# A change to a kernel

A Trainium2 kernel in Tile. Each change is traced through the code before it is run; then its result is given, and at the end why.

## The inputs

From the reference program:

~~~python
D_MODEL = 1024
BATCH = 1
SEQ = 2048
DEPTH = 1
N_META = 16
BLOCK = 128
PAD = BLOCK - N_META
HEAD_DIM = 64
SB_HEADS = 8
SB_WIDTH = SB_HEADS * HEAD_DIM
SWA_Q_HEADS = 16
SWA_KV_HEADS = 2
SWA_GROUP = SWA_Q_HEADS // SWA_KV_HEADS
SWA_WIDTH = SWA_Q_HEADS * HEAD_DIM
SWA_KV_WIDTH = SWA_KV_HEADS * HEAD_DIM
WINDOW = 128
ROPE_THETA = 10000.0
RMS_EPS = 1e-6
SPLITS = (SB_WIDTH, SB_WIDTH, SB_WIDTH, SWA_WIDTH, SWA_KV_WIDTH, SWA_KV_WIDTH, SB_WIDTH, SWA_WIDTH, D_MODEL, D_MODEL)
IN_COLS = sum(SPLITS)
kernel_name = "hybrid_stickbreak_swa_sink_gated"
_drawn_inputs = setup_inputs
def setup_inputs(seed: int = 0) -> dict:
    key = jax.random.key(seed)
    ks = jax.random.split(key, 10)
    f32 = jnp.float32
    x = jax.random.normal(ks[0], (BATCH, SEQ, D_MODEL), f32)
    meta_tokens = jax.random.normal(ks[1], (N_META, D_MODEL), f32)
    norm_gain = 1.0 + 0.02 * jax.random.normal(ks[2], (DEPTH, D_MODEL), f32)
    w_in = jax.random.normal(ks[3], (DEPTH, D_MODEL, IN_COLS), f32) * D_MODEL ** -0.5
    w_branch_sb = jax.random.normal(ks[4], (DEPTH, SB_WIDTH, D_MODEL), f32) * SB_WIDTH ** -0.5
    w_branch_swa = jax.random.normal(ks[5], (DEPTH, SWA_WIDTH, D_MODEL), f32) * SWA_WIDTH ** -0.5
    w_out = jax.random.normal(ks[6], (DEPTH, D_MODEL, D_MODEL), f32) * D_MODEL ** -0.5
    attn_sinks = jax.random.normal(ks[7], (DEPTH, SWA_Q_HEADS), f32)
    final_norm_gain = 1.0 + 0.02 * jax.random.normal(ks[8], (D_MODEL,), f32)
    return {"x": x, "meta_tokens": meta_tokens, "norm_gain": norm_gain, "w_in": w_in,
            "w_branch_sb": w_branch_sb, "w_branch_swa": w_branch_swa, "w_out": w_out,
            "attn_sinks": attn_sinks, "final_norm_gain": final_norm_gain}
def setup_inputs(seed=0):
    import zlib
    import numpy as np
    out = dict(_drawn_inputs(seed))
    spreads = {}
    factors = {'meta_tokens': 4.942, 'norm_gain': 8.0, 'attn_sinks': 8.0, 'final_norm_gain': 3.0}
    for name, (base, spread) in spreads.items():
        noise = np.random.default_rng([zlib.crc32(name.encode()), seed]).standard_normal(out[name].shape)
        drawn = base * np.exp(spread * noise) if base else spread * noise
        out[name] = __import__('jax').numpy.asarray(drawn.astype(out[name].dtype))
    for name, factor in factors.items():
        out[name] = (out[name] * factor).astype(out[name].dtype)
    return out
~~~

## The kernel

This version passes the check below. Parts that the changes do not touch are left out, as marked.

~~~python
from contextlib import ExitStack
import concourse.bass as bass
import concourse.tile as tile
from concourse import mybir
from concourse._compat import with_exitstack
F32 = mybir.dt.float32
F32R = mybir.dt.float32r
I32 = mybir.dt.int32
AF = mybir.ActivationFunctionType
ALU = mybir.AluOpType
AX = mybir.AxisListType
PSUM = bass.MemoryType.PSUM
DRAM = bass.MemoryType.DRAM
P = 128
D = 1024
KT = D // P
SEQ = 2048
NM = 16
GT = 512
RW = GT + NM
NB = SEQ // P
EPS = 1e-6
# ... lines 23 to 30 left out
AB = 6
QW = 6.0
C_SBQ, C_SBK, C_SBV, C_SWQ, C_SWK, C_SWV, C_SBZ, C_SWZ, C_GSB, C_GSW = (
# ... lines 34 to 37 left out
def tile_kernel(ctx, tc, x, xt, meta, metat, gain, w_in, w_sb, w_sw, w_out, sinks, fgain,
                cost, sint, ident_c, sel_c, out):
    nc = tc.nc
    V, A, G, T = nc.vector, nc.scalar, nc.gpsimd, nc.tensor
    def DMA(dst, src):
        nc.sync.dma_start(*(t.bitcast(F32) if t.dtype == F32R else t for t in (dst, src)))
    ctx.enter_context(tc.manual_schedule(engines={mybir.EngineType.PE}))
    cp = ctx.enter_context(tc.tile_pool(name="const", bufs=1, side="left"))
    dp = ctx.enter_context(tc.tile_pool(name="dram", bufs=1, space=DRAM))
    pp = ctx.enter_context(tc.tile_pool(name="ps", bufs=1, space=PSUM))
    def ps(tag):
        return pp.tile([P, 512], F32, tag=tag, name="ps_" + tag, bufs={"g": 2, "z": 2, "zm": 1, "t": 2, "o": 1}[tag])
# ... lines 50 to 71 left out
    vd = [[dram(f"vd{p}_{g}", [2, P, 4, P], F32R) for g in range(4)] for p in range(4)]
    zs = [[dram(f"zs{p}_{g}", [P, GT]) for g in range(4)] for p in range(4)]
    zw = [[dram(f"zw{p}_{g}", [P, GT]) for g in range(4)] for p in range(8)]
    gs = [[dram(f"gs{p}_{g}", [P, GT]) for g in range(4)] for p in range(8)]
    gw = [[dram(f"gw{p}_{g}", [P, GT]) for g in range(4)] for p in range(8)]
    od = [[dram(f"od{p}_{g}", [P, GT]) for g in range(4)] for p in range(4)]
    ow = [[dram(f"ow{p}_{g}", [P, GT]) for g in range(4)] for p in range(8)]
    ksv = dram("ksv", [P, 4, P], F32R)
    vsv = dram("vsv", [P, 2 * P], F32R)
    vsplit, hsplit = [False], [True]
    def split(h, l, src):
        if hsplit[0]:
            A.copy(h, src)
        else:
            G.tensor_scalar(h, src, 1.0, 1.0, op0=ALU.mult, op1=ALU.mult)
        (V if vsplit[0] else G).tensor_tensor(l, src, f32(h), op=ALU.subtract)
    def evac_split(h, l, acc, scale=1.0):
        A.activation(h, acc, AF.Copy, scale=scale)
        V.scalar_tensor_tensor(l, acc, scale, f32(h), op0=ALU.mult, op1=ALU.subtract)
    def rsqrt(r, ssq, pool):
        V.tensor_scalar(ssq, ssq, 1.0 / D, EPS, op0=ALU.mult, op1=ALU.add)
        A.activation(r, ssq, AF.Ln)
        A.activation(r, r, AF.Exp, scale=-0.5)
        t = pool.tile([P, 4], F32, tag="nwt", name="nwt", bufs=2)[:r.shape[0], :r.shape[1]]
        V.tensor_tensor(t, r, r, op=ALU.mult)
        V.tensor_tensor(t, t, ssq, op=ALU.mult)
        V.tensor_scalar(t, t, -0.5, 1.5, op0=ALU.mult, op1=ALU.add)
        V.tensor_tensor(r, r, t, op=ALU.mult)
    clock = [0.0]
    def weave(main, side, ratio, credit=0.0):
        for c in main:
            clock[0] += c
            credit = min(credit + c * ratio, 6.0)
            while credit > 0:
                n = next(side, None)
                if n is None:
                    credit = float("-inf")
                    break
                if n == 0:
                    credit = 0.0
                    break
                credit -= n
        return credit
    def chain(*gens):
        for g in gens:
            yield from g
    def drain(*gens):
        for _ in chain(*gens):
            pass
    wp = ctx.enter_context(tc.tile_pool(name="w", bufs=1, side="right"))
    kept = {}
    put_off, ready = [], {}
    def load(c0, w=w_in):
        raw = wp.tile([P, KT, P], F32, tag="raw", name="raw", bufs=2)[:, :w.shape[2], :]
        DMA(raw, w[c0 // P])
        return raw
    def weights(c0, w=w_in, raw=None):
        if c0 in ready:
            return ready.pop(c0)
        n = w.shape[2]
        wh, wl = (wp.tile([P, KT, P], F32R, tag=t, name=t, bufs=3)[:, :n, :] for t in ("wh", "wl"))
        key = w.name, c0
        if key in kept:
            for t, k in zip((wh, wl), kept.pop(key)):
                DMA(t, k)
            return wh, wl
        raw = load(c0, w) if raw is None else raw
        split(wh, wl, raw)
        kept[key] = [dram(f"{t}_{w.name}_{c0}", [P, n, P], F32R) for t in "hl"]
        for t, k in zip((wh, wl), kept[key]):
            if put_off is None:
                DMA(k, t)
            else:
                put_off.append((k, t))
        return wh, wl
    cst = ExitStack()
    def rings():
        lp = cst.enter_context(tc.tile_pool(name="cl", bufs=1, side="left"))
        return lambda dt=F32R: lp.tile([P, GT], dt, tag="L", name="ringl", bufs=32)
    def gated(src, zz, k, g, ring, stg):
# ... lines 152 to 154 left out
        V.tensor_tensor(a, a, b, op=ALU.mult)
        h, l = ring(), ring()
        A.copy(h, a)
        V.tensor_tensor(l, a, f32(h), op=ALU.subtract)
        return h, l
    def finish(ringl, osw, first):
        cp = cst.enter_context(tc.tile_pool(name="wb", bufs=1, side="right"))
        banks = iter(range(1 << 30))
        def bank():
            return ps("gzt"[next(banks) % 3])
        def ringr(dt=F32R):
            return cp.tile([P, GT], dt, tag="R", name="ringr", bufs=32)
        def small(tag, bufs):
            return cp.tile([P, GT], F32, tag=tag, name=tag, bufs=bufs)
        fg = cp.tile([P, D], F32, name="fg")
        DMA(fg, fgain.to_broadcast([P, D]))
        def project(acc, ws, ox):
            nk = len(ox)
            for k in range(nk):
                (wh, wl), (h, l) = ws, ox[k]
# ... lines 175 to 177 left out
        for half, groups in enumerate(halves):
            part, merged, wo = {}, {}, {}
            def out_weights(k, ch):
                raw = small("a", AB)
                DMA(raw, w_out[0, k * P:(k + 1) * P, ch * GT:(ch + 1) * GT])
                h, l = wo[k, ch] = ringr(), ringr()
                A.copy(h, raw)
                V.tensor_tensor(l, raw, f32(h), op=ALU.subtract)
# ... lines 186 to 188 left out
            for d, g in order:
                if d == 4 and g == groups[0]:
                    osb = {(k, g): gated(od, zs, k, g, ringr, lambda: small("a", AB)) for g in groups for k in range(4)}
                if d not in ws_of:
                    ws_of[d] = first if half == d == 0 else weights(d * P, w_sw)
                ws = ws_of[d]
                acc = bank()
                project(acc, ws, [osw[k, g] for k in range(8)])
                gt = small("gt", 3)
                DMA(gt, gw[d][g])
                part[d, g] = ringr(F32)
                V.tensor_tensor(part[d, g], acc, gt, op=ALU.mult)
            for d in range(8):
                ws = weights(d * P, w_sb)
                for g in groups:
                    acc = bank()
                    project(acc, ws, [osb[k, g] for k in range(4)])
                    gt = small("gt", 3)
                    DMA(gt, gs[d][g])
                    V.tensor_tensor(gt, acc, gt, op=ALU.mult)
                    V.tensor_tensor(gt, gt, part[d, g], op=ALU.add)
                    mh, ml = merged[d, g] = ringl(), ringl()
# ... lines 211 to 221 stand in the diff
                            row = g * GT + t * P
                            if ch == 0:
                                res[t] = cp.tile([P, D], F32, tag="xr", name="res", bufs=3)
                                DMA(res[t], x[row:row + P, :])
                            acc = bank()
                            ts = slice(t * P, (t + 1) * P)
                            for k in range(KT):
                                (mh, ml), (wh, wl) = merged[k, g], wo[k, ch]
                                T.matmul(acc, lhsT=mh[:, ts], rhs=wh, start=k == 0, stop=False)
                                T.matmul(acc, lhsT=mh[:, ts], rhs=wl, start=False, stop=False)
                                T.matmul(acc, lhsT=ml[:, ts], rhs=wh, start=False, stop=k == KT - 1)
                            r = res[t][:, cs]
                            V.tensor_tensor(r, acc, r, op=ALU.add)
                            sq = cp.tile([P, GT], mybir.dt.bfloat16, tag="a", name="sq", bufs=AB)
# ... lines 236 to 253 stand in the diff
            osw = osw2
    fst = ExitStack()
    xp = fst.enter_context(tc.tile_pool(name="x", bufs=1, side="right"))
    tp = fst.enter_context(tc.tile_pool(name="tmp", bufs=1, side="right"))
    xh, xl = {}, {}
    def tmp(dt=F32, rows=P):
        return tp.tile([rows, GT], dt, tag="tmp", name="tmp", bufs=7)
# ... lines 261 to 267 stand in the diff
            for f in range(2):
                t = ring_x()
# ... lines 270 to 278 stand in the diff
        acc = ps("t")
# ... lines 280 to 287 stand in the diff
        A.copy(rb, spread(rs, P, 4))
        return rb
    def x_tiles(key, n):
        xh[key] = xp.tile([P, KT, GT], F32R, tag=f"xh{n}", name="xh")
        xl[key] = xp.tile([P, KT, GT], F32R, tag=f"xl{n}", name="xl")
    def normal(g, k, t, rb):
        V.scalar_tensor_tensor(t, t, gn[:, k:k + 1], rb, op0=ALU.mult, op1=ALU.mult)
        A.copy(xh[g][:, k, :], t)
        yield
        V.tensor_tensor(xl[g][:, k, :], t, f32(xh[g][:, k, :]), op=ALU.subtract)
    def prep(g, rs):
        x_tiles(g, g % 2)
        rb = scale_rows(rs)
        for k in range(KT):
            t = ring_x()
            DMA(t, xt[g, k])
            drain(normal(g, k, t, rb))
    def prep_meta(rs):
        t = ring_x()[:, :KT * NM].rearrange("p (k t) -> p k t", k=KT)
        DMA(t, metat.rearrange("(k p) t -> p k t", p=P))
# ... lines 308 to 313 stand in the diff
        wh, wl = w
        for k in range(KT):
            T.matmul(acc, lhsT=wh[:, k, :], rhs=xh[g][:, k, :], start=k == 0, stop=False)
            T.matmul(acc, lhsT=wh[:, k, :], rhs=xl[g][:, k, :], start=False, stop=False)
            T.matmul(acc, lhsT=wl[:, k, :], rhs=xh[g][:, k, :], start=False, stop=k == KT - 1)
            if k < KT - 1 or pm is not None:
                yield 0.65
        if pm is not None:
            gemm_meta(pm, w)
    def gemm_meta(pm, w):
        for k in range(KT):
            for t in w:
                T.matmul(pm[:48, :P], lhsT=mx[:, k, :], rhs=t[:, k, :], start=k == 0 and t is w[0],
                         stop=k == KT - 1 and t is w[1])
    def meta_sum(pm):
        t = tp.tile([NM, P], F32, tag="ms", name="ms", bufs=2)
        A.copy(t, pm[32:48, :P])
        V.tensor_tensor(t, pm[0:NM, :P], t, op=ALU.add)
        return t
    def meta_cols(ms, bank="zm"):
# ... lines 334 to 341 stand in the diff
        yield 0.65
    def sb_k(p):
        def use(g, acc, ms):
            h, l = tmp(F32R), tmp(F32R)
            evac_split(h, l, acc)
            for i, t in enumerate((h, l)):
# ... lines 348 to 354 stand in the diff
                    for i, t in enumerate((h, l)):
                        DMA(kd[p][3][i][:, GT:], t)
                pending.append(later)
        return weights(C_SBK + p * P), use, True
    def sb_q(p):
        def use(g, acc, ms):
            h, l = tmp(F32R), tmp(F32R)
            evac_split(h, l, acc, 0.125)
            DMA(qd[p][g][0], h)
            DMA(qd[p][g][1], l)
        return weights(C_SBQ + p * P), use, False
    def to_rows(acc, hv, lv):
        t = tmp()
        A.copy(t, acc)
        def later():
            tr = ps("zm")
            for i in range(4):
                T.transpose(tr[:, i * P:(i + 1) * P], t[:, i * P:(i + 1) * P], ident)
            evac_split(hv, lv, tr.rearrange("p (b a d) -> p b a d", b=4, a=2))
        return later
    def meta_rows(ms, hv, lv):
# ... lines 376 to 391 stand in the diff
            A.copy(t, acc)
            V.tensor_tensor(d[:, :GT - 1], t[:, 1:], acc[:, :GT - 1], op=ALU.subtract)
            f0 = p % 2 * 8
            A.copy(vf[:, f0 + g % 2 * 4:f0 + g % 2 * 4 + 4], t.rearrange("p (b q) -> p b q", b=4)[:, :, 0])
            def join(nxt):
                V.tensor_tensor(d[:, GT - 1:], nxt, t[:, GT - 1:], op=ALU.subtract)
                if g % 2 == 0:
                    A.copy(vn[:, p:p + 1], t[:, 0:1])
            def rows():
                tr = ps("zm")
                for i in range(4):
                    T.transpose(tr[:, i * P:(i + 1) * P], d[:, i * P:(i + 1) * P], ident)
                vt = tp.tile([P, 4, 2, P], F32R, tag="vt", name="vt", bufs=1)
                evac_split(vt[:, :, :, 0:64], vt[:, :, :, 64:128], tr.rearrange("p (b a d) -> p b a d", b=4, a=2))
                DMA(vd[p][g].rearrange("a p b d -> p b a d"), vt)
            def firsts():
                tr = ps("zm")
                T.transpose(tr[:8, :P], vf[:, f0:f0 + 8], ident)
                vb = tmp(F32R)[:8, :2 * P].rearrange("p (a d) -> p a d", a=2)
                meta_rows(tr[:8, :P], vb[:, :, 0:64], vb[:, :, 64:128])
                DMA(vm[64 + 4 * g:72 + 4 * g, p], vb)
            def meta():
                mc = meta_cols(ms)
                m = tmp()
                mv, md = m[:, :NM + 1], m[:, 32:32 + NM]
                G.memset(mv[:, NM:], 0.0)
                A.copy(mv[:, :NM], mc)
                V.tensor_tensor(md, mv[:, 1:], mv[:, :NM], op=ALU.subtract)
                join(mv[:, 0:1])
                def turned():
                    tr = ps("t")
                    T.transpose(tr[:NM, :P], md, ident)
                    meta_rows(tr[:NM, :P], vm[0:NM, p, :, 0:64], vm[0:NM, p, :, 64:128])
                    A.copy(vm[32:32 + NM, p], f32(vm[0:NM, p]))
                    rows()
                soon.append(turned)
            if ms is None:
# ... lines 429 to 435 stand in the diff
            e = tmp()
            A.activation(e, acc, AF.Sigmoid)
            if silu:
                V.tensor_tensor(e, acc, e, op=ALU.mult)
            DMA(dst[g], e)
        return weights(c0), use, False
    def tiles_by_tile(makes, groups, meta=False):
        for mk in makes:
# ... lines 444 to 458 stand in the diff
        ct = sp.tile([P, 2 * GT], F32, name="ct")
        sn = sp.tile([P, 2 * GT], F32, name="sn")
        DMA(ct, cost[:, groups[0] * GT:(groups[0] + 2) * GT])
        DMA(sn, sint[:, groups[0] * GT:(groups[0] + 2) * GT])
        if half == 0:
            cm = sp.tile([P, NM], F32, name="cm")
            sm = sp.tile([P, NM], F32, name="sm")
            DMA(cm, cost[:, SEQ:])
            DMA(sm, sint[:, SEQ:])
            V.memset(f32(kk[:, :, 8 * P:]), 0.0)
            V.memset(f32(vv[:, 8]), 0.0)
        else:
            DMA(kk[:, :, 8 * P:], ksv)
            DMA(vv[:, 8].rearrange("p a d -> p (a d)"), vsv)
        def rope(acc, c, s, t, u, scale):
            for o in range(0, P, 64):
                A.activation(u[o:o + 32], acc[o + 32:o + 64], AF.Copy, scale=scale)
                A.activation(u[o + 32:o + 64], acc[o:o + 32], AF.Copy, scale=scale)
            V.scalar_tensor_tensor(t, acc, scale, c, op0=ALU.mult, op1=ALU.mult)
            V.tensor_tensor(u, u, s, op=ALU.mult)
            G.tensor_tensor(t, t, u, op=ALU.add)
        def put_k(t, c0, n):
            cs = slice(c0, c0 + n)
            for a in range(2):
                r = slice(64 * a, 64 * a + 64)
                o = slice(64 - 64 * a, 128 - 64 * a)
                for d in (r, o):
                    A.copy(kk[d, 2 * a, cs], t[r])
                for d in (r, o):
                    V.tensor_tensor(kk[d, 2 * a + 1, cs], t[r], f32(kk[r, 2 * a, cs]), op=ALU.subtract)
        def cols(n):
            return slice(n * GT, (n + 1) * GT)
        def sw_k():
            def use(g, acc, ms):
                n = g - groups[0]
                t = tmp()
                rope(acc, ct[:, cols(n)], sn[:, cols(n)], t, tmp(), 1.0)
                put_k(t, n * GT, GT)
                if ms is not None:
                    def later():
                        t, u = (tmp()[:, :NM] for _ in range(2))
                        rope(meta_cols(ms), cm, sm, t, u, 1.0)
                        put_k(t, 8 * P, NM)
                    pending.append(later)
            return weights(C_SWK), use, True
        def sw_v():
            def use(g, acc, ms):
                n = g - groups[0]
                rows = to_rows(acc, vv[:, 4 * n:4 * n + 4, :, 0:64], vv[:, 4 * n:4 * n + 4, :, 64:128])
                def later():
                    rows()
                    if ms is not None:
                        meta_rows(ms, vv[:NM, 8, :, 0:64], vv[:NM, 8, :, 64:128])
                    if half == 0 and n == 0:
                        DMA(ksv, kk[:, :, 0:P])
                        DMA(vsv, vv[:, 0].rearrange("p a d -> p (a d)"))
                pending.append(later)
            return weights(C_SWV), use, True
        qs = {}
        def sw_q(p):
            def use(g, acc, ms):
                n = g - groups[0]
                t = tmp()
                rope(acc, ct[:, cols(n)], sn[:, cols(n)], t, tmp(), 0.125)
                q = sp.tile([P, 2, GT], F32R, tag="q", name="q", bufs=QB)
                for a in range(2):
                    r = slice(64 * a, 64 * a + 64)
                    o = slice(64 - 64 * a, 128 - 64 * a)
                    A.copy(q[r, a, :], t[r])
                    V.tensor_tensor(q[o, a, :], t[r], f32(q[r, a, :]), op=ALU.subtract)
                qs[p, g] = q, clock[0] + QW
            return weights(C_SWQ + p * P), use, False
        def scores(s, g, i, st):
# ... lines 532 to 534 left out
            edge = half == 0 and blk == 7
# ... lines 536 to 538 left out
            for pr in range(2):
                acc = ps("z")
# ... lines 541 to 546 left out
                nk = NM if edge else P
                A.copy(sc[:, 2 * pr:2 * pr + 2, :nk], av[:, :, 1, :nk])
# ... lines 549 to 551 left out
            for hh in range(4):
                A.activation(sc[:, hh, :], sc[:, hh, :], AF.Exp, bias=nm[:, hh:hh + 1], accum_out=den[:, hh:hh + 1])
            V.reciprocal(den, den)
            V.tensor_tensor(sc[:, :, :P], sc[:, :, :P], den.unsqueeze(2).to_broadcast([P, 4, P]), op=ALU.mult)
            st["sc"] = sc
        dv = []
        def differences(b):
            w = tmp().rearrange("p (b a d) -> p b a d", b=2, a=2)
            V.tensor_tensor(w, f32(vv[:, b:b + 2]), f32(vv[:, b + 1:b + 3]), op=ALU.subtract)
            t = tmp()[:, :2 * P].rearrange("p (b a d) -> p b a d", b=2, a=2)
            V.tensor_tensor(t, w[:, :, :, 0:64], w[:, :, :, 64:], op=ALU.add)
            d = ring_x(F32R).rearrange("p (b a d) -> p b a d", b=2, a=2)
            A.copy(d[:, :, :, 0:64], t)
            V.tensor_tensor(d[:, :, :, 64:], t, f32(d[:, :, :, 0:64]), op=ALU.subtract)
            dv.extend([d[:, 0], d[:, 1]])
        def turn(s, g, i, st):
            tr = ps("t")
            for hh in range(4):
                T.transpose(tr[:, hh * P:(hh + 1) * P], st["sc"][:, hh, :P], ident)
            ph, pl, ch, cl = (sp.tile([P, 4, P], F32R, tag=t, name=t, bufs=1) for t in ("ph", "pl", "ch", "cl"))
            evac_split(ph, pl, tr.rearrange("p (a k) -> p a k", a=4))
            for full, cur in ((ph, ch), (pl, cl)):
                G.affine_select(out=cur, in_=f32(full), pattern=[[0, 4], [-1, P]],
                                compare_op=ALU.is_ge, fill=0.0, base=0, channel_multiplier=1)
            st["p"] = (ph, pl, ch, cl)
        def values(s, g, i, st):
# ... lines 578 to 581 left out
            o = ps("o")
            vc, vp = dv[blk][:, kv, :], vv[:, blk + 1, kv, :]
            ph, pl, ch, cl = (t.rearrange("p a k -> p (a k)") for t in st["p"])
            for j, (lv, rp) in enumerate(((vp, ph), (vp, pl), (vc, ch), (vc, cl))):
                T.matmul(o, lhsT=lv, rhs=rp, start=j == 0, stop=j == 3)
            t = tmp(rows=64)
            A.copy(t, o[64:128])
            ov = o[0:64].rearrange("p (b a q) -> p b a q", b=2, a=2)
            tv = t.rearrange("p (b a q) -> p b a q", b=2, a=2)
            for a in range(2):
                V.tensor_tensor(os_[0][64 * a:64 * a + 64, :, i * P:(i + 1) * P],
                                ov[:, :, a, :], tv[:, :, a, :], op=ALU.add)
# ... lines 594 to 616 left out
    def stick(groups, bp):
# ... lines 618 to 625 left out
        def load_kv(h, g):
# ... lines 627 to 630 left out
            for c in range(g, 4):
# ... lines 632 to 634 left out
                cs = slice(c0, c0 + GT + (NM if c == 3 else 0))
                DMA(kt[h][0:64, cs], kd[p][c][0][r])
                DMA(kt[h][64:128, cs], kd[p][c][1][r])
                v = vc[h, c] = bp.tile([P, 4, P], F32R, tag="v", name="vc", bufs=5)
                DMA(v, vd[p][c][a])
        def load_q(h, g):
            p, a = divmod(h, 2)
            r = slice(64 * a, 64 * a + 64)
            q1 = bp.tile([P, GT], F32R, tag="q1", name="q1", bufs=2)
            q2 = bp.tile([P, GT], F32R, tag="q2", name="q2", bufs=2)
# ... lines 645 to 649 left out
        def row(h, g, n, j):
# ... lines 651 to 657 left out
            end = b0 + nb == NB
            w = nb * P + (NM if end and nb < 4 else 0)
            k0 = (b0 - 4 * groups[0]) * P
            own = end and nb == 4
            z = ps("z")
            zm = ps("zm") if own else None
            for t, qt in enumerate(st["q"]):
                lq = qt[:, j * P:(j + 1) * P]
                T.matmul(z[:, :w], lhsT=lq, rhs=kt[h][:, k0:k0 + w], start=t == 0, stop=t == 1)
                if own:
                    T.matmul(zm[:, :NM], lhsT=lq, rhs=kt[h][:, k0 + w:k0 + w + NM], start=t == 0, stop=t == 1)
            r = bp.tile([P, RW], F32, tag="row", name="row", bufs=12)
            A.activation(r[:, :w], z[:, :w], AF.Sigmoid, scale=-1.0)
            if own:
                A.activation(r[:, w:w + NM], zm[:, :NM], AF.Sigmoid, scale=-1.0)
                w += NM
# ... lines 674 to 676 left out
            V.tensor_tensor_scan(r[:, :w], r[:, :w], r[:, :w], last[j] if n else 1.0, op0=ALU.mult, op1=ALU.min)
            last[j] = r[:, w - 1:w]
            rows_of[h, g, n, j] = r
        def turn(h, g, n, i):
            i = 3 - i if n == 0 else i
            nr = i + 1 if n == 0 else 4
            tr = ps("t")
# ... lines 684 to 687 left out
            wh = bp.tile([P, GT], F32R, tag="wh", name="wth", bufs=3)
            wl = bp.tile([P, GT], F32R, tag="wl", name="wtl", bufs=3)
            evac_split(wh[:, :m], wl[:, :m], tr[:, :m])
            av_todo.append((h, g, vc[h, g + n][:, i, :], wh[:, :m], wl[:, :m], n == 0 and i == 3, i == (0 if g == 3 else 3) and g + n == 3))
        def turn_meta(h, g):
            p, a = divmod(h, 2)
            tr = ps("zm")
            for j in range(4):
                T.transpose(tr[:NM, j * P:(j + 1) * P], rows_of[h, g, 3 - g, j][:, GT - P * j:GT - P * j + NM], ident)
            w = wm[g % 2]
            evac_split(w[0:NM], w[32:32 + NM], tr[:NM])
            av_todo.append((h, g, vm[:, p, a, :], w, None, False, False))
        def values():
            h, g, v, wh, wl, first, last = av_todo.pop(0)
            st = state[h, g]
            if first:
                st["o"] = ps("o")
            o = st["o"]
            n = wh.shape[1]
            for r in (wh, wl):
                if r is not None:
                    T.matmul(o[:, :n], lhsT=v, rhs=r, start=first and r is wh, stop=last and r is wl)
            if last:
                p, a = divmod(h, 2)
                t = tmp(rows=64)
                A.copy(t, o[64:128])
                V.tensor_tensor(t, o[0:64], t, op=ALU.add)
                DMA(od[p][g][64 * a:64 * a + 64], t)
            return 0.22 if wl is None else 0.43
        steps = [(h, g, n, j) for h in range(8) for g in reversed(groups) for n in range(4 - g) for j in range(4)]
        n = len(steps)
        turned = []
        for s in range(n + LT + 3):
            if s < n:
                row(*steps[s])
                yield 0.45
            t = s - LT
            if 0 <= t < n:
                if sum(steps[t][1:3]) == steps[t][3] == 3:
                    turn_meta(*steps[t][:2])
                    turned.append(s)
                    yield 0.43
                turn(*steps[t])
                turned.append(s)
                yield 0.43
            while av_todo and turned[0] < s - 1:
                del turned[0]
                yield values()
    sbt = [lambda p=p, f=f: f(p) for f, p in ((sb_k, 0), (sb_k, 1), (sb_q, 0), (sb_v, 0), (sb_v, 1), (sb_q, 1),
                                              (sb_k, 2), (sb_v, 2), (sb_q, 2), (sb_k, 3), (sb_v, 3), (sb_q, 3))]
    gts = ([lambda p=p: gate(C_SBZ + p * P, zs[p], True) for p in range(4)]
# ... lines 739 to 741 left out
    halves = ([2, 3], [0, 1])
    g0, g1 = halves[0]
    with (tc.tile_pool(name="start", bufs=1, side="left") as bp,
          tc.manual_schedule(engines={mybir.EngineType.DVE, mybir.EngineType.Activation, mybir.EngineType.SP})):
        hsplit[0] = vsplit[0] = True
        raws, accs, ms = [], {}, [None] * 3
        def unscaled(g, k, t):
            DMA(t, xt[g, k])
            uh, ul = xh["u", g][:, k, :], xl["u", g][:, k, :]
            A.activation(uh, t, AF.Copy, scale=gn[:, k:k + 1])
            V.scalar_tensor_tensor(ul, t, gn[:, k:k + 1], f32(uh), op0=ALU.mult, op1=ALU.subtract)
        def wide(g, i):
            t = bp.tile([P, D], F32, tag="row0", name="row0", bufs=3)
            DMA(t, x[g * GT + i * P:g * GT + (i + 1) * P, :])
            return t
        def square(t, ssq, i, f=0):
            A.activation(t, t, AF.Square, accum_out=ssq[:, f, i:i + 1])
        def products(g, n, tag):
            accs[g, n] = ps(tag)
            drain(gemm(accs[g, n], ts[n][0], ("u", g)))
        def meta_product(n):
            pm = ps("zm")
            gemm_meta(pm, ts[n][0])
            ms[n] = meta_sum(pm)
        def out_of(g, n, rb):
            t = tmp()
            V.tensor_tensor(t, accs[g, n], rb, op=ALU.mult)
            yield
            ts[n][1](g, t, ms[n] if g == g0 else None)
        def in_turns(*gens):
# ... lines 772 to 798 stand in the diff
        xl["u", g1] = bp.tile([P, KT, GT], F32R, tag="ul", name="ul")
# ... lines 800 to 848 stand in the diff
            vsplit[0] = True
            if not m:
# ... lines 851 to 871 stand in the diff
            drain(side)
            flush_all()
# ... lines 874 to 896 stand in the diff
                        A.preload_act_table_set("natural_log_exp_and_others")
                else:
                    drain(tiles_by_tile([mk], groups))
                for k, g in todo[:4]:
                    osw[k, g] = gated(ow, zw, k, g, ringl, tmp)
                del todo[:4]
            for k, g in todo:
                osw[k, g] = gated(ow, zw, k, g, ringl, tmp)
    first = weights(0, w_sw)
    fst.close()
    finish(ringl, osw, first)
    cst.close()
_OUT = (2048, 1024)
def kernel(**inputs):
    import numpy as np
    import concourse.bacc as bacc
    from concourse.bass_utils import run_bass_kernel_spmd
    a = {k: np.asarray(v) for k, v in inputs.items()}
    half = 32
    inv = np.power(10000.0, (-np.arange(half, dtype=np.float32) / np.float32(half)).astype(np.float64)).astype(np.float32)
    pos = np.arange(SEQ + NM - 1, -1, -1, dtype=np.float32)
# ... lines 918 to 922 left out
    arrays = {
        "x": a["x"][0, ::-1],
        "xt": a["x"][0, ::-1].reshape(4, GT, KT, P).transpose(0, 2, 3, 1),
        "meta": a["meta_tokens"][::-1],
# ... lines 927 to 941 left out
    args = [nc.dram_tensor(f"in_{k}", v.shape, mybir.dt.from_np(v.dtype), kind="ExternalInput").ap()
            for k, v in arrays.items()]
    args.append(nc.dram_tensor("out_0", _OUT, F32, kind="ExternalOutput").ap())
# ... lines 945 to 948 left out
~~~

## The check

Each version is built for the chip and then run in the instruction-level simulator with its race detector on. The run must end, and the outputs must be finite and agree with the reference within bounds. A version can fail by a data race, a semaphore race, a deadlock, NaN or inf, wrong values, a read of memory that it has not written, or a refusal by the build. The simulator fills memory that was never written with NaN and refuses most reads of bytes that still belong to an earlier tile. Tile gives a tile its slot at its first write; tiles of one tag take their slots in the order in which the code first writes them, while other ready work may be reordered; a deadlock over slots is found when the kernel is built.

## Change 1, to the kernel above

~~~diff
--- before.py
+++ after.py
@@ -211,11 +211,10 @@
                     A.copy(mh, gt)
                     V.tensor_tensor(ml, gt, f32(mh), op=ALU.subtract)
                 out_weights(d, 0)
-            for k in range(KT):
-                out_weights(k, 1)
             for g in groups:
                 for t0 in range(0, 4, 2):
                     res, ssq = {}, {}
+                    end = (half, g, t0) == (1, groups[1], 2)
                     for ch in range(2):
                         cs = slice(ch * GT, (ch + 1) * GT)
                         for t in (t0, t0 + 1):
@@ -236,18 +235,38 @@
                             if ch == 0:
                                 ssq[t] = cp.tile([P, 2], F32, tag="ssq", name="ssq2", bufs=4)
                             A.activation(sq, r, AF.Square, accum_out=ssq[t][:, ch:ch + 1])
+                            if end and t == 3:
+                                V.tensor_tensor(r, r, fg[:, cs], op=ALU.mult)
+                                if ch == 0:
+                                    s0 = cp.tile([P, 1], F32, tag="rs", name="rs2", bufs=4)
+                                    V.tensor_scalar(s0, ssq[t][:, 0:1], 1.0 / D, EPS, op0=ALU.mult, op1=ALU.add)
+                        if (g, t0, ch) == (groups[0], 0, 0):
+                            for k in range(KT):
+                                out_weights(k, 1)
                     for t in (t0, t0 + 1):
                         row = g * GT + t * P
+                        if end and t == 3:
+                            s1 = ssq[t][:, 1:2]
+                            rs, u = (cp.tile([P, 1], F32, tag="rs", name="rs2", bufs=4) for _ in range(2))
+                            A.activation(rs, s1, AF.Ln, bias=s0, scale=1.0 / D)
+                            A.activation(rs, rs, AF.Exp, scale=-0.5)
+                            V.tensor_scalar(u, s1, 1.0 / D, s0, op0=ALU.mult, op1=ALU.add)
+                            V.scalar_tensor_tensor(u, rs, rs, u, op0=ALU.mult, op1=ALU.mult)
+                            V.tensor_scalar(u, u, -0.5, 1.5, op0=ALU.mult, op1=ALU.add)
+                            a, b = (res[t][:, ch * GT:(ch + 1) * GT] for ch in range(2))
+                            A.activation(a, a, AF.Copy, scale=rs)
+                            V.tensor_scalar(b, b, rs, u, op0=ALU.mult, op1=ALU.mult)
+                            DMA(out[row:row + P, GT:], b)
+                            A.activation(a, a, AF.Copy, scale=u)
+                            DMA(out[row:row + P, :GT], a)
+                            continue
                         V.tensor_tensor(ssq[t][:, 0:1], ssq[t][:, 0:1], ssq[t][:, 1:2], op=ALU.add)
                         rs = cp.tile([P, 1], F32, tag="rs", name="rs2", bufs=4)
                         rsqrt(rs, ssq[t][:, 0:1], cp)
                         for ch in range(2):
                             cs = slice(ch * GT, (ch + 1) * GT)
                             V.scalar_tensor_tensor(res[t][:, cs], res[t][:, cs], rs, fg[:, cs], op0=ALU.mult, op1=ALU.mult)
-                            if (half, g, t) == (1, groups[1], 3):
-                                DMA(out[row:row + P, cs], res[t][:, cs])
-                        if (half, g, t) != (1, groups[1], 3):
-                            DMA(out[row:row + P, :], res[t])
+                        DMA(out[row:row + P, :], res[t])
                 if half == 0:
                     g2 = halves[1][g - groups[0]]
                     osw2.update({(k, g2): gated(ow, zw, k, g2, ringl, lambda: small("a", AB)) for k in range(8)})
@@ -261,7 +280,7 @@
     def ring_x(dt=F32):
         return tp.tile([P, GT], dt, tag="xs", name="xs", bufs=XS)
     def sums():
-        return tp.tile([P, 2, 4], F32, tag="ssq", name="ssq", bufs=2)
+        return tp.tile([P, 2, 4], F32, tag="ssq", name="ssq", bufs=3)
     def squares(src, rows, n):
         ssq = sums()
         for i in range(n):
@@ -270,9 +289,9 @@
                 DMA(t[:rows], src[i * rows:(i + 1) * rows, f * GT:(f + 1) * GT])
                 A.activation(t[:rows], t[:rows], AF.Square, accum_out=ssq[:rows, f, i:i + 1])
         return ssq
-    def scales(ssq, rows, n):
+    def scales(ssq, rows, n, tag="rs"):
         V.tensor_tensor(ssq[:rows, 0, :n], ssq[:rows, 0, :n], ssq[:rows, 1, :n], op=ALU.add)
-        rs = tp.tile([P, 4], F32, tag="rs", name="rs", bufs=2)
+        rs = tp.tile([P, 4], F32, tag=tag, name="rs", bufs=2)
         rsqrt(rs[:rows, :n], ssq[:rows, 0, :n], tp)
         return rs
     def spread(rs, rows, n):
@@ -280,8 +299,8 @@
         for i in range(n):
             T.transpose(acc[:, i * rows:(i + 1) * rows], rs[:rows, i:i + 1].to_broadcast([rows, P]), ident[:rows, :rows])
         return acc[:, :n * rows]
-    def group_scales(g):
-        return scales(squares(x[g * GT:(g + 1) * GT, :], P, 4), P, 4)
+    def group_scales(g, tag="rs"):
+        return scales(squares(x[g * GT:(g + 1) * GT, :], P, 4), P, 4, tag)
     def scale_rows(rs, rb=None):
         if rb is None:
             rb = tp.tile([P, GT], F32, tag="rb", name="rb", bufs=1)
@@ -308,6 +327,7 @@
         rows = spread(rs, NM, 1)
         V.tensor_tensor(t, t, gn.unsqueeze(2).to_broadcast([P, KT, NM]), op=ALU.mult)
         V.tensor_tensor(t, t, rows.unsqueeze(1).to_broadcast([P, KT, NM]), op=ALU.mult)
+        yield
         A.copy(mx[:, :, 0:NM], t)
         V.tensor_tensor(mx[:, :, 32:], t, f32(mx[:, :, 0:NM]), op=ALU.subtract)
     def gemm(acc, w, g, pm=None):
@@ -334,8 +354,8 @@
         tr = ps(bank)
         T.transpose(tr[:, :NM], ms, ident[:NM, :NM])
         return tr[:, :NM]
-    def col_tile(w, g, use, first=False):
-        acc = ps("g")
+    def col_tile(w, g, use, first=False, bank="g"):
+        acc = ps(bank)
         pm = ps("zm") if first else None
         yield from gemm(acc, w, g, pm)
         use(g, acc, None if pm is None else meta_sum(pm))
@@ -348,7 +368,7 @@
                 DMA(kd[p][g][i][:, :GT], t)
             if ms is not None:
                 def later():
-                    mc = meta_cols(ms, "zm" if p != 1 else "t")
+                    mc = meta_cols(ms, "t" if p < 2 else "zm")
                     h, l = tmp(F32R)[:, :NM], tmp(F32R)[:, :NM]
                     A.copy(h, mc)
                     V.tensor_tensor(l, mc, f32(h), op=ALU.subtract)
@@ -376,16 +396,16 @@
         mv = ms.rearrange("p (a d) -> p a d", a=2)
         A.copy(hv, mv)
         V.tensor_tensor(lv, mv, f32(hv), op=ALU.subtract)
-    pending, soon = [], []
+    pending, soon, late = [], [], []
     def flush(queue):
         todo = queue[:]
         del queue[:]
         for f in todo:
             f()
     def flush_all():
-        while soon or pending:
-            flush(soon)
-            flush(pending)
+        while soon or late or pending:
+            for queue in (soon, late, pending):
+                flush(queue)
     def sb_v(p):
         def use(g, acc, ms):
             t, d = tmp(), tmp()
@@ -429,7 +449,7 @@
                 join(vn[:, p:p + 1] if g % 2 else vf[:, f0 + 4:f0 + 5])
             pending.append(rows if ms is None else meta)
             if g % 2 == 0:
-                pending.append(lambda: soon.append(firsts))
+                pending.append(lambda: late.append(firsts))
         return weights(C_SBV + p * P), use, "back"
     def gate(c0, dst, silu):
         def use(g, acc, ms):
@@ -444,15 +464,15 @@
             w, use, wants = mk()
             for n, g in enumerate(reversed(groups) if wants == "back" else groups):
                 yield from lagged(col_tile(w, g, use, meta and wants and n == 0))
-    def by_group(ts, groups, meta=False):
-        for n, g in enumerate(groups):
+    def by_group(ts, groups, meta=False, bank="g"):
+        for g in groups:
             for w, use, wants in ts:
-                yield from lagged(col_tile(w, g, use, meta and wants and n == 0))
+                yield from lagged(col_tile(w, g, use, meta, bank))
     def lagged(gen):
         for n, c in enumerate(gen):
             yield c
-            if n in (1, 6):
-                flush(soon if n == 1 else pending)
+            if n in (2, 4, 6):
+                flush({2: soon, 4: late, 6: pending}[n])
     def window(half, groups, sp):
         kk = sp.tile([P, 4, 9 * P], F32R, name="kk")
         vv = sp.tile([P, 9, 2, P], F32R, name="vv")
@@ -772,27 +792,30 @@
             live = list(gens)
             while live:
                 live = [i for i in live if next(i, i) is not i]
+        ssq0, ssq1 = sums(), sums()
+        for t in (ssq0, ssq1):
+            V.memset(t, 0.0)
         ts = [sbt[0]()]
         x_tiles(("u", g0), 1)
         for k in range(KT):
             raws.append(bp.tile([P, GT], F32, tag="raw0", name="raw0", bufs=KT))
             unscaled(g0, k, raws[k])
-        ts.extend([sbt[2](), sbt[1]()])
-        rsm = scales(squares(meta, NM, 1), NM, 1)
+        ts.append(sbt[2]())
+        ssm = squares(meta, NM, 1)
+        ts.append(sbt[1]())
         products(g0, 0, "g")
         products(g0, 1, "g")
-        prep_meta(rsm)
-        ssq0, ssq1 = sums(), sums()
-        for t in (ssq0, ssq1):
-            V.memset(t, 0.0)
-        rows = [wide(g0, i) for i in range(3)]
-        for i, t in enumerate(rows):
-            square(t, ssq0, i)
-        rows = [ring_x() for _ in range(2)]
-        for f, t in enumerate(rows):
-            DMA(t, x[g0 * GT + 3 * P:g0 * GT + 4 * P, f * GT:(f + 1) * GT])
-        for f, t in enumerate(rows):
-            square(t, ssq0, 3, f)
+        metas = prep_meta(scales(ssm, NM, 1))
+        next(metas)
+        def blocks(g):
+            r = slice(g * GT + 3 * P, (g + 1) * GT)
+            ts = [(wide(g, i), i, 0) for i in range(3)] + [(ring_x(), 3, f) for f in range(2)]
+            for t, i, f in ts[3:]:
+                DMA(t, x[r, f * GT:(f + 1) * GT])
+            return ts
+        for t, i, f in blocks(g0):
+            square(t, ssq0, i, f)
+        drain(metas)
         rs = scales(ssq0, P, 4)
         products(g0, 2, "z")
         xh["u", g1] = bp.tile([P, KT, GT], F32R, tag="uh", name="uh")
@@ -800,49 +823,46 @@
         for k in range(KT):
             if k == 2:
                 rb0 = scale_rows(rs, bp.tile([P, GT], F32, tag="rb0", name="rb0"))
-            unscaled(g1, k, bp.tile([P, GT], F32, tag="raw1", name="raw1", bufs=4))
+            unscaled(g1, k, bp.tile([P, GT], F32, tag="raw1", name="raw1", bufs=4) if k < 4 else tmp())
         products(g1, 0, "z")
         x_tiles(g0, 0)
-        rows = [wide(g1, i) for i in range(3)]
+        todo = blocks(g1)
         raw2 = [load(c) for c in (C_SWK, C_SWV)]
-        for k, t in put_off[:2]:
+        for k, t in put_off:
             DMA(k, t)
+        del put_off[:]
         for k in range(0, KT, 2):
+            if k == 6:
+                hsplit[0] = False
+                ready.update({c: weights(c, raw=raw) for c, raw in zip((C_SWK, C_SWV), raw2)})
             in_turns(*(normal(g0, j, raws[j], rb0) for j in (k, k + 1)))
             if k == 2:
                 meta_product(0)
-            if k:
-                square(rows[k // 2 - 1], ssq1, k // 2 - 1)
-        t = wide(g1, 3)
-        for k, t_ in put_off[2:]:
-            DMA(k, t_)
-        del put_off[:]
-        square(t, ssq1, 3)
+            for t, i, f in todo[:2]:
+                square(t, ssq1, i, f)
+            del todo[:2]
         products(g1, 1, "o")
+        rs = scales(ssq1, P, 4)
         meta_product(2)
-        hsplit[0] = False
-        ready.update({c: weights(c, raw=raw) for c, raw in zip((C_SWK, C_SWV), raw2)})
         new = [ring_x() for _ in range(4)]
         for k, t in enumerate(new):
             DMA(t, xt[g1, k])
-        in_turns(*(out_of(g0, n, rb0) for n in range(2)))
-        rs = scales(ssq1, P, 4)
         products(g1, 2, "t")
         rb1 = scale_rows(rs)
+        in_turns(*(out_of(g0, n, rb0) for n in range(3)))
+        x_tiles(g1, 1)
+        for k in range(4, KT):
+            new.append(ring_x())
+            DMA(new[k], xt[g1, k])
+        for k in range(0, KT, 2):
+            in_turns(*(normal(g1, j, new[j], rb1) for j in (k, k + 1)))
         for k, t in put_off:
             DMA(k, t)
-        x_tiles(g1, 1)
-        in_turns(out_of(g0, 2, rb0), normal(g1, 0, new[0], rb1))
-        for k in range(1, KT):
-            if k >= 4:
-                new.append(ring_x())
-                DMA(new[k], xt[g1, k])
-        in_turns(*(normal(g1, j, new[j], rb1) for j in (1, 2)))
-        in_turns(*(normal(g1, j, new[j], rb1) for j in (3, 4)))
-        in_turns(*(normal(g1, j, new[j], rb1) for j in (5, 6, 7)))
     put_off = None
     for n in range(3):
         drain(out_of(g1, n, rb1))
+    held = pending[:]
+    del pending[:]
     for half, groups in enumerate(halves):
         with tc.tile_pool(name=f"swa{half}", bufs=1, side="left") as sp:
             m = half == 0
@@ -851,21 +871,23 @@
                 ts = [mk() for mk in sbt[:3]]
                 rs = rs1
             if not m:
-                drain(by_group(ts[:2], groups[:1]))
                 prep(groups[1], rs)
-                drain(by_group(ts[2:], groups[:1]), by_group(ts, groups[1:]))
+                drain(by_group(ts, groups[:1]), by_group(ts, groups[1:]))
             if m:
                 late_consts()
             sw_k, sw_v, sw_q, attend, ending = window(half, groups, sp)
             q = [[lambda p=p: sw_q(p) for p in (2 * s, 2 * s + 1)] for s in range(4)]
             steps = [(s, g) for s in range(4) for g in groups]
             if m:
-                drain(by_group([sw_k(), sw_v()], groups, m))
+                ws = [sw_k(), sw_v()]
+                drain(by_group(ws, groups[:1]))
+                pending.extend(held)
+                drain(by_group(ws, groups[1:], True, "z"))
             else:
                 drain(tiles_by_tile([sw_k, sw_v], groups))
             drain(tiles_by_tile(q[0], groups[:1]), tiles_by_tile(sbt[3:4], groups, m))
             main = chain(*[chain(tiles_by_tile(q[s], [g]), tiles_by_tile(sbt[3 + j:4 + j], groups, m))
-                           for j, (s, g) in enumerate(steps) if j], tiles_by_tile([sbt[11], *gts[:2]], groups, m))
+                           for j, (s, g) in enumerate(steps) if j], tiles_by_tile([sbt[11], *gts[:3]], groups, m))
             side = attend()
             weave(main, side, 4 * 2.15 / 20.8 * SR)
             ending.append(1)
@@ -874,23 +896,25 @@
         with tc.tile_pool(name=f"sb{half}", bufs=1, side="left") as bp:
             vsplit[0] = False
             side = stick(groups, bp)
-            drain(tiles_by_tile(gts[2:3], groups))
+            drain(tiles_by_tile(gts[3:4], groups))
+            rest = 25 if half == 0 else 23
+            cost_sb = 8 * sum(4 * (4 - g) for g in groups) * 1.31 + 16 * 0.75
+            ratio = cost_sb / ((rest - 4) * 10.4)
+            left = weave(tiles_by_tile(gts[4:14], groups), side, ratio)
             if half == 0:
                 rs0, rs1 = (group_scales(g) for g in halves[1])
-            n_mid = 22 if half == 0 else 20
-            cost_sb = 8 * sum(4 * (4 - g) for g in groups) * 1.31 + 16 * 0.75
-            weave(tiles_by_tile(gts[3:3 + n_mid], groups), side, cost_sb / (n_mid * 10.4))
+            weave(tiles_by_tile(gts[14:rest], groups), side, ratio, left)
             drain(side)
         if half == 0:
-            ts = [mk() for mk in gts[3 + n_mid:]]
+            ts = [mk() for mk in gts[rest:]]
             drain(by_group(ts, groups[:1]), by_group(ts[:1], groups[1:]))
             prep(halves[1][0], rs0)
             drain(by_group(ts[1:], groups[1:]))
         else:
             ringl = rings()
             osw = {}
-            todo = [(k, g) for k in range(8) for g in halves[0]]
-            for mk in gts[3 + n_mid:]:
+            todo = [(k, g) for g in halves[0] for k in range(8)]
+            for mk in gts[rest:]:
                 if mk is gts[-1]:
                     with tc.manual_schedule(engines={mybir.EngineType.Activation}):
                         drain(tiles_by_tile([mk], groups))
~~~

### Trace

1. Hunks in order.
- `finish`: `out_weights(k, 1)` moves behind the first ch 0 pass (tags `a`, `R`). `end` marks half 1, last group, t0=2. There t=3 gets an early `fg` multiply, `s0`, `rs`, `u` (tag `rs`, 4 slots) and two half-row stores.
- `sums` goes from 2 to 3 slots. `scales` and `group_scales` take a tag. `prep_meta` becomes a generator.
- `col_tile` and `by_group` take a bank, and `meta` now reaches every group passed. `meta_cols` uses `t` for p<2.
- Queue `late` is added. Flush points become n=2, 4, 6.
- Start phase: reordered DMAs, `tmp()` for `raw1` at k>=4, squares by `blocks`, early weights for SWK/SWV, three `out_of` in turns, all of `new` loaded before `normal`.
- `held`, the half-0 meta order, the half-1 prep order, gate slices, `group_scales` in mid-weave, and g-major `todo`.

2. Is `wo[k, 1]` written before it is read? At (groups[0], 0, ch 0) both t passes read only `wo[k, 0]`. The eight calls then trace before ch 1 reads `wo[k, 1]`. Later groups reuse the same entries. Tag `R`: 16 tiles for ch 0 plus 16 for ch 1 make 32, and the `part` and `osb` tiles have had their last reader in the d loop. After the d loop, tag `a` now begins with `sq`, `sq`, then raws; each `sq` is freed by its own Square and each raw by its copy and subtract. PE order reaches the ch 0 matmuls without any ch 1 weight, so no cycle forms.

3. The final tile's arithmetic. At ch 0, `s0 = ssq0/D + EPS`. Square reads `r` before `V.tensor_tensor(r, r, fg...)` overwrites it, a traced WAR. At the end `Ln(s1/D + s0)` followed by Exp(-0.5) gives `rs`. Then `u = s1/D + s0`, then `rs*rs*u`, then `1.5 - 0.5*u`, the same Newton step as `rsqrt`. Half `b` takes `rs*u` in one op; half `a` takes `rs` and then `u` on ScalarE. Both already hold `fg`. The ch 0 slice is scaled before the ch 1 add, but the slices are disjoint. Pointer scalars are F32 `[P,1]` in SBUF, and both share one dtype, as the Trainium skill's VectorE page requires. Tag `rs`: s0, t=2's rs, rs, u are four tiles for four slots, and older ones are freed by their `scalar_tensor_tensor`. Values agree.

4. `sums` slots. `ssq0` and `ssq1` are memset first, and `squares(meta, NM, 1)` is the third: three live, three slots. Growth is one tiny tile. `blocks` gives i=0..2 with f=0 and i=3 with f=0,1; the zeroed f=1 columns 0..2 are added by `scales`. Correct for both groups. The squares of g1 come out as 2, 2, 1, 0 over k=0,2,4,6, so all five precede `scales(ssq1...)`.

5. `prep_meta`: `next(metas)` runs to the bare yield after both multiplies, and `drain(metas)` writes `mx` before `meta_product(0)` at k==2. PSUM `rows` has its last read before the yield. Tag `rs` of `tp`: the third tile (ssq1) needs the meta one released, and its transposes are issued already.

6. Do early weights deadlock? Tags `wh`/`wl` have 3 slots: sbk0, sbq0, sbk1. SWK is the fourth and needs sbk0 free: `products(g1, 0)` and `meta_product(0)` precede it, and its DRAM copies are in the `put_off` loop ahead. SWV is the fifth and needs sbq0 free, whose last reader `products(g1, 1, "o")` is traced after. DVE is in manual order, so its subtract for SWV stalls the queue at k==6. Does PE need anything behind that stall? PE runs products(g1,0), meta_product(0), products(g1,1). The last needs `uh`/`ul` of g1 (ACT and DVE work before this loop), sbq0 weights, and bank `o`, unused so far. `meta_product(0)` needs `mx` and `zm`. None lies behind k==6, so PE finishes and DVE resumes. No cycle.

7. `raw` has 2 slots: SWV's load is the fifth and waits for sbk1's split, already issued on ACT and DVE. SP is not circular. `del put_off[:]` precedes the new weights, which append four pairs, stored at the end of the block.

8. `new[4..7]` now load before any `normal` of g1. XS is set in unprinted lines. Should it be below 8, SP waits on `new[7]` for `normal(g1, 0)`, which needs only `new[0]`, `rb1`, `gn` and the xh1 tile. No later SP transfer is needed by it, and the kd/qd stores of `out_of` stand ahead. It closes either way.

9. `tmp`, 7 slots. raw1 takes four, freed by `unscaled`. Three `out_of` give t0,t1,t2,h0,l0,h1,l1 = 7; h2 takes t0's slot after use 0's evacuation, and l2 takes one freed by use 0 or 1. Both are earlier in the ACT and DVE queues.

10. Start-phase banks: g has g0's 0 and 1; z has g0's 2 and g1's 0; o has g1's 1; t has g1's 2, leaving one `t` slot for `scale_rows(rs)`. Its earlier users (meta rows, rb0) are read. `x_tiles(g1, 1)` replaces `("u", g0)`, whose products are all issued.

11. `held` holds the two sb_k closures, reading `ms[0]` and `ms[2]`, both `ms` slots. The g=2 pass takes no meta. In SWK at g=3, n=6 flushes SWV's g=2 rows and both closures; only then does `meta_sum` take an `ms` slot. SWV at g=3 takes the other, and SWK's `later` flushes at its n=6. SWV's own flushes in the first q tile, before `attend` starts, so `kk`/`vv` block 8 is written before it is read. `ksv` still saves n==0 after `rows()`. Bank `z` there reuses accumulators read by `out_of`.

12. Meta bank `zm`: `pm` is first written by `gemm_meta` after all flush points, and each flushed use of `zm` is evacuated by its closure. Flush n=2 for `turned` keeps `m` and `d` one yield longer: d, m and the next t, d leave three slots for the side.

13. `late`: `firsts` goes pending, then late, and runs two tiles later. Within one half, `vf` at `f0` is rewritten only by p+2. `flush_all` loops over all three queues before the stick phase reads `vm`.

14. Gates: 0..2, 3, 4..13, 14..rest-1, rest.. cover each once; rest is 25 or 23 as 3+22 and 3+20. `left` may be minus infinity, which merely keeps the side idle. `rs0`, `rs1` fill the two `rs` slots until their preps. Half 1 `prep(groups[1])` writes xh1 after group 3's last gemm. `todo` stays 16 pairs for `ringl`'s 32 tiles.

15. Weighing: no fault is established. The riskiest new access is the SWV weight write into a slot whose last reader is traced later, closed by `products(g1, 1, "o")` needing nothing from DVE past k==6. Unprinted XS and `order` leave a small doubt over slots. The forecast is a pass, with deadlock the likeliest alternative.

Verdict before the run: it passes the check (chance of passing: 82 in 100).

### Result

The version passed the check.

## Why change 1 passed

A near version deadlocked:

~~~text
DeadlockException: Deadlock detected!
Tile xs_446 (needed by I-448, InstDMACopy from kernel.py::43) is waiting for a slot of tag 'xs' (without tag= or offset=, a tile's tag is its name) of pool 'tmp' (bufs=4); all of that tag's slots are held by xs_359, xs_362, xs_433, xs_445.
Tile ssq_358 (needed by I-361, InstActivation from kernel.py::290) is waiting for a slot of tag 'ssq' (without tag= or offset=, a tile's tag is its name) of pool 'tmp' (bufs=2); all of that tag's slots are held by ssq_304, ssq_305.
If the tiles on a line above must be live at the same time, raise bufs= for their tag or give some of them another tag.
[cut]
~~~

From that version to this one:

~~~diff
--- before.py
+++ after.py
@@ -281,5 +281,5 @@
         return tp.tile([P, GT], dt, tag="xs", name="xs", bufs=XS)
     def sums():
-        return tp.tile([P, 2, 4], F32, tag="ssq", name="ssq", bufs=2)
+        return tp.tile([P, 2, 4], F32, tag="ssq", name="ssq", bufs=3)
     def squares(src, rows, n):
         ssq = sums()
~~~

The place most easily broken is the head of the start block. `ssq0, ssq1 = sums(), sums()` and their `V.memset` now come before `ssm = squares(meta, NM, 1)`, so three `ssq` tiles are live together. `bufs=3` in `sums()` gives each its own slot.

With `bufs=2`, the message shows `ssq_304` and `ssq_305` holding both slots while `ssq_358`, needed by activation I-361, waits. By trace order these are likely `ssq0`, `ssq1` and the meta sums. `ssq0` is last used in `rs = scales(ssq0, P, 4)`, which needs the squares of `blocks(g0)`. Those squares stand behind the meta squares on the Activation engine, whose order is manual here, so the slot can never come free. The `xs` line follows from this: two held tiles are likely the unsquared meta halves, one is the tile of `prep_meta`, and the first `ring_x()` of `blocks` has the fourth, so the next load, I-448, also waits.

In the kernel before the change, two slots sufficed because `scales(squares(meta, NM, 1), NM, 1)` was traced before `ssq0` and `ssq1` existed. The deciding rule, a slot taken at first write and given back only after the last use, comes from the stated check and the message. The near version gave no program, so nothing reached a chip.

The trace in hindsight. The forecast was right. Step 4 decided it: "three live, three slots" is the count that the near version breaks, though the trace did not follow two slots to a deadlock, and step 15 ranked the SWV weight slot as the riskiest instead.

Step 8 is false in "SP waits on `new[7]` for `normal(g1, 0)`". The message gives 4 `xs` slots, so `new[4]` waits for `normal(g1, 0)` and `new[7]` for `normal(g1, 3)`. Its conclusion stands, since the stores of `out_of` are ahead and those normals need no later transfer.

Steps 8 and 15 left XS open. The message settles its value, and the pass settles that no slot deadlock exists in this build, the unprinted `order` included.

To carry over. When a tile's first write is moved ahead of another tile of the same tag under a manual engine order, count the tiles of that tag live together. Then check whether the last use of each holder stands behind the instruction that waits for the slot.
